# A change to a kernel

A Trainium2 kernel in Tile. Each change is traced through the code before it is run; then its result is given, and at the end why.

## The inputs

From the reference program:

~~~python
D_MODEL = 1024
BATCH = 1
SEQ = 512
DEPTH = 1
CHUNK = 64
NORM_EPS = 1e-6
A_WIDTH = D_MODEL // 2
A_EXPAND = 128
A_HEADS = A_WIDTH // A_EXPAND
A_DV = A_WIDTH // A_HEADS
B_HEADS = 4
B_DK = 64
B_DV = 2 * B_DK
B_QK = B_HEADS * B_DK
B_V = B_HEADS * B_DV
ROPE_BASE = 10000.0
C_HEADS = 4
C_DK = 64
C_DV = 128
C_QK = C_HEADS * C_DK
C_V = C_HEADS * C_DV
GK_RANK = 16
GK_NORMALIZER = 16.0
N_BRANCHES = 3
SPLIT_SIZES = (A_WIDTH, A_WIDTH, A_WIDTH, A_WIDTH,
               B_QK, B_QK, B_V, B_V,
               C_QK, C_QK, C_V, C_V, GK_RANK,
               N_BRANCHES * D_MODEL)
PROJ_WIDTH = int(sum(SPLIT_SIZES))
SPLIT_POINTS = tuple(int(s) for s in np.cumsum(SPLIT_SIZES)[:-1])
FFN_HIDDEN = ((8 * D_MODEL + 3 * 256 - 1) // (3 * 256)) * 256
kernel_name = "hybrid_hgrn2_retnet_gla_gated_trunk"
_drawn_inputs = setup_inputs
def setup_inputs(seed: int = 0) -> dict:
    key = jax.random.key(seed)
    ks = jax.random.split(key, 17)
    f32 = jnp.float32
    nrm = jax.random.normal
    return {
        "x": nrm(ks[0], (BATCH, SEQ, D_MODEL), f32),
        "norm_mix": 1.0 + 0.02 * nrm(ks[1], (DEPTH, D_MODEL), f32),
        "w_in": nrm(ks[2], (DEPTH, D_MODEL, PROJ_WIDTH), f32) * D_MODEL ** -0.5,
        "lb_logits": 0.1 * nrm(ks[3], (DEPTH, A_WIDTH), f32),
        "w_gk_up": nrm(ks[4], (DEPTH, GK_RANK, C_QK), f32) * GK_RANK ** -0.5,
        "b_gk": 0.1 * nrm(ks[5], (DEPTH, C_QK), f32),
        "gn_a": 1.0 + 0.02 * nrm(ks[6], (DEPTH, A_DV), f32),
        "gn_c": 1.0 + 0.02 * nrm(ks[7], (DEPTH, C_DV), f32),
        "w_br_a": nrm(ks[8], (DEPTH, A_WIDTH, D_MODEL), f32) * A_WIDTH ** -0.5,
        "w_br_b": nrm(ks[9], (DEPTH, B_V, D_MODEL), f32) * B_V ** -0.5,
        "w_br_c": nrm(ks[10], (DEPTH, C_V, D_MODEL), f32) * C_V ** -0.5,
        "w_out": nrm(ks[11], (DEPTH, D_MODEL, D_MODEL), f32) * D_MODEL ** -0.5,
        "norm_ffn": 1.0 + 0.02 * nrm(ks[12], (DEPTH, D_MODEL), f32),
        "w_ffn_gate": nrm(ks[13], (DEPTH, D_MODEL, FFN_HIDDEN), f32) * D_MODEL ** -0.5,
        "w_ffn_up": nrm(ks[14], (DEPTH, D_MODEL, FFN_HIDDEN), f32) * D_MODEL ** -0.5,
        "w_ffn_down": nrm(ks[15], (DEPTH, FFN_HIDDEN, D_MODEL), f32) * FFN_HIDDEN ** -0.5,
        "norm_final": 1.0 + 0.02 * nrm(ks[16], (D_MODEL,), f32),
    }
def setup_inputs(seed=0):
    import zlib
    import numpy as np
    out = dict(_drawn_inputs(seed))
    spreads = {}
    factors = {'b_gk': 3.937, 'gn_a': 8.0, 'gn_c': 8.0, 'norm_ffn': 4.331, 'norm_final': 2.857}
    for name, (base, spread) in spreads.items():
        noise = np.random.default_rng([zlib.crc32(name.encode()), seed]).standard_normal(out[name].shape)
        drawn = base * np.exp(spread * noise) if base else spread * noise
        out[name] = __import__('jax').numpy.asarray(drawn.astype(out[name].dtype))
    for name, factor in factors.items():
        out[name] = (out[name] * factor).astype(out[name].dtype)
    return out
~~~

## The kernel

This version passes the check below. Lines that stand in the diff are not repeated here, as marked.

~~~python
import math
from contextlib import ExitStack
import concourse.bass as bass
import concourse.tile as tile
from concourse import mybir
from concourse._compat import with_exitstack
F32 = mybir.dt.float32
F32R = mybir.dt.float32r
U32 = mybir.dt.uint32
AF = mybir.ActivationFunctionType
ALU = mybir.AluOpType
P = 128
L = 512
D = 1024
KT = D // P
NT = L // P
FFN = 2816
FT = FFN // P
EPS = 1e-6
SIZES = (512, 512, 512, 512, 256, 256, 512, 512, 256, 256, 512, 512, 16, 3072)
NAMES = ("a_q", "a_f", "a_i", "a_g", "b_q", "b_k", "b_v", "b_g", "c_q", "c_k", "c_v", "c_g", "c_r", "gates")
OFF = {}
_o = 0
for _n, _s in zip(NAMES, SIZES):
    OFF[_n] = _o
# ... lines 26 to 32 stand in the diff
def trunk_kernel(ctx: ExitStack, tc: tile.TileContext, xT, vecs, w_main, w_v, w_r, w_gk, w_br, w_out, w_gu,
                 w_down, masks, diag, rot, out):
    nc = tc.nc
# ... lines 36 to 43 stand in the diff
    def temp(shape=(P, L), dtype=F32, name="t"):
        return tpool.tile(list(shape), dtype, tag="t", name=name)
    def psj(shape=(P, L)):
# ... lines 47 to 67 stand in the diff
        return (hi[:, :sz].rearrange("p (k n) -> p k n", n=n), lo[:, :sz].rearrange("p (k n) -> p k n", n=n))
    def mm3(ps, ah, al, bh, bl, start, stop):
# ... lines 70 to 78 stand in the diff
            lo = xpool.tile([P, L], F32R, tag=f"xl{kt}", name=f"xl{kt}")
            xw = temp(name="xw")
            nc.vector.tensor_scalar(xw, xs, col(wcol + kt), None, op0=ALU.mult)
# ... lines 82 to 136 stand in the diff
    lbe = cpool.tile([P, 4], F32, tag="lbe", name="lbe")
    lbr = cpool.tile([P, 4], F32, tag="lbr", name="lbr")
    lgt = vec[:, V_LB:V_LB + 4]
    nc.vector.tensor_tensor(lbe, lgt, lgt, op=ALU.subtract)
    nc.scalar.activation(lbe, lbe, AF.Exp)
    nc.vector.reciprocal(lbr, lbe)
    nc.vector.tensor_tensor(lbr, lbr, lbe, op=ALU.mult)
# ... lines 144 to 153 stand in the diff
            v = slot(name="v")
            nc.scalar.activation(v, pss[t], AF.Copy, scale=rcol[:, t:t + 1])
            vs.append(v)
        return vs
    vA = vevac(psA)
    def silu_q(ps, dst):
        z = temp(name="z")
        nc.vector.tensor_tensor(z, ps, R, op=ALU.mult)
        s = temp(name="sg")
        nc.scalar.activation(s, z, AF.Sigmoid)
        nc.gpsimd.tensor_tensor(dst, z, s, op=ALU.mult)
    unitsA = []
    for h in range(4):
        q, k, f = slot(name="qa"), slot(name="ka"), slot(name="fa")
        silu_q(proj(CH["a_q"] + h), q)
        ps = proj(CH["a_f"] + h)
        z = temp(name="z")
        nc.vector.tensor_tensor(z, ps, R, op=ALU.mult)
        s = temp(name="sp")
        nc.scalar.activation(s, z, AF.Sigmoid)
        nc.gpsimd.tensor_scalar(f, s, oml[:, h:h + 1], lbc[:, h:h + 1], op0=ALU.mult, op1=ALU.add)
        s2 = temp(name="sn")
# ... lines 176 to 218 stand in the diff
                            nc.tensor.matmul(ps[:, b, :], lhsT=k[sl, 2 * b * P:(2 * b + 1) * P],
                                             rhs=q[sl, (2 * b + 1) * P:(2 * b + 2) * P], start=True, stop=True)
                        nc.scalar.copy(pt2, ps)
                    else:
                        ps = psm((P, 2, 2 * P))
                        for b in range(2):
                            nc.tensor.matmul(ps[:, b, :], lhsT=k[sl, b * P:(b + 1) * P], rhs=q[sl, 2 * P:],
# ... lines 226 to 233 stand in the diff
                    qv = q.rearrange("p (b two h) -> p b two h", two=2, h=half)[:, :, 1, :]
                    kv = k.rearrange("p (b two h) -> p b two h", two=2, h=half)[:, :, 0, :]
                    nc.vector.tensor_tensor(qv, qv, cv[:, :, 0:1].to_broadcast([P, nb, half]), op=ALU.mult)
                    nc.vector.tensor_tensor(kv, kv, cv[:, :, 1:2].to_broadcast([P, nb, half]), op=ALU.mult)
                    if m < L // 2:
                        new = tt[:, off:off + nb]
                        nc.vector.tensor_tensor(new, cv[:, :, 0], cv[:, :, 1], op=ALU.mult)
# ... lines 241 to 247 stand in the diff
        ps = psm()
        for t in range(NT):
            nc.tensor.matmul(ps[:, t * P:(t + 1) * P], lhsT=vs[t][:, hs], rhs=ptd[:, t, :], start=t == 0, stop=False)
        for b in range(2):
            nc.tensor.matmul(ps[:, (2 * b + 1) * P:(2 * b + 2) * P], lhsT=vs[2 * b][:, hs], rhs=pt2[:, b, :],
                             start=False, stop=False)
# ... lines 254 to 295 stand in the diff
                else:
                    t = temp(name="mt")
# ... lines 298 to 406 stand in the diff
        xr = temp(name="xres")
        nc.scalar.dma_start(xr, xT[:, dt, :])
        ps = psj()
        for kt in range(KT):
            mm3(ps, wh[:, kt, :], wl[:, kt, :], mh[kt], ml[kt], kt == 0, kt == KT - 1)
        h = slot(name="hT")
# ... lines 413 to 420 stand in the diff
        for g in range(2):
            wh, wl = wload(w_gu[g, ft], KT, P)
            ps = psj()
            for kt in range(KT):
                mm3(ps, wh[:, kt, :], wl[:, kt, :], xh[kt], xl[kt], kt == 0, kt == KT - 1)
            pss.append(ps)
        z = temp(name="fz")
        nc.vector.tensor_tensor(z, pss[0], R2, op=ALU.mult)
        nc.scalar.activation(z, z, AF.Silu)
        nc.gpsimd.tensor_tensor(z, z, R2, op=ALU.mult)
        hr = temp(name="hr")
        nc.vector.tensor_tensor(hr, pss[1], z, op=ALU.mult)
# ... lines 433 to 457 stand in the diff
    f32 = np.float32
    def cols(v):
        return v.reshape(-1, P).T
    def tiled(w):
        k, n = w.shape
        return w.reshape(k // P, P, n // P, P).transpose(2, 1, 0, 3)
    x = a["x"][0]
    w_in = a["w_in"][0]
    sec = {n: w_in[:, OFF[n]:OFF[n] + s] for n, s in zip(NAMES, SIZES)}
    def evenodd(w):
        w = w.reshape(D, 4, 32, 2)
        return np.concatenate([w[..., 0].reshape(D, P), w[..., 1].reshape(D, P)], axis=1)
    main = np.concatenate([tiled(w) for w in (sec["a_q"], sec["a_f"], sec["a_g"], evenodd(sec["b_q"]),
                                              evenodd(sec["b_k"]), sec["b_g"], sec["c_q"], sec["c_k"], sec["c_g"],
                                              sec["gates"])])
    w_v = np.stack([sec[n].reshape(4, 2, P, L).transpose(0, 2, 1, 3) for n in ("a_i", "b_v", "c_v")])
    w_r = sec["c_r"].reshape(KT, P, 16).transpose(1, 0, 2)
    w_br = np.stack([a[n][0].reshape(4, P, 4, 2, P).transpose(2, 1, 3, 0, 4) for n in ("w_br_a", "w_br_b", "w_br_c")])
# ... lines 476 to 484 stand in the diff
    lg = np.log(1.0 - 2.0 ** (-5.0 - np.arange(4, dtype=np.float64)))
    pos = np.arange(L, dtype=np.float64) - L // 2
    dq = np.exp(lg[:, None] * pos[None, :])[:, None, :]
    dk = np.exp(-lg[:, None] * pos[None, :])[:, None, :] * 64 ** -0.5
    rot = np.stack([(np.cos(ang) * dq).reshape(P, L), (np.sin(ang) * dq).reshape(P, L),
                    (np.cos(ang) * dk).reshape(P, L), (np.sin(ang) * dk).reshape(P, L)]).astype(f32)
    return {
        "xT": x.reshape(L, KT, P).transpose(2, 1, 0),
        "vecs": vecs,
        "w_main": main.reshape(NCHUNK, P, D),
        "w_v": w_v.reshape(3, 4, P, 1024),
        "w_r": w_r,
        "w_gk": a["w_gk_up"][0],
        "w_br": w_br.reshape(3, 4, P, 1024),
        "w_out": tiled(a["w_out"][0]).reshape(KT, P, D),
        "w_gu": np.stack([tiled(a["w_ffn_gate"][0]), tiled(a["w_ffn_up"][0])]).reshape(2, FT, P, D),
        "w_down": tiled(a["w_ffn_down"][0]),
        "masks": masks,
        "diag": diag,
        "rot": rot,
    }
def kernel(**inputs):
    import numpy as _np
    import concourse.bacc as _bacc
    import concourse.tile as _tile
    from concourse import mybir as _mybir
    from concourse.bass_utils import run_bass_kernel_spmd as _run
    nc = _bacc.Bacc("TRN2", target_bir_lowering=False, num_devices=1)
    arrays, args = {}, []
    for name, a in _layout(inputs).items():
        a = _np.ascontiguousarray(a)
        arrays[f"in_{name}_dram"] = a
        args.append(nc.dram_tensor(f"in_{name}_dram", a.shape, _mybir.dt.from_np(a.dtype), kind="ExternalInput").ap())
    args.append(nc.dram_tensor("out_0_dram", (KT, P, L), F32, kind="ExternalOutput").ap())
    with _tile.TileContext(nc) as tc:
        trunk_kernel(tc, *args)
    r = _run(nc, [arrays], core_ids=[0])
    got = r.results[0]["out_0_dram"]
    return _np.ascontiguousarray(got.reshape(D, L).T).reshape(1, L, D)
~~~

## The check

Each version is built for the chip and then run in the instruction-level simulator with its race detector on. The run must end, and the outputs must be finite and agree with the reference within bounds. A version can fail by a data race, a semaphore race, a deadlock, NaN or inf, wrong values, a read of memory that it has not written, or a refusal by the build. The simulator fills memory that was never written with NaN and refuses most reads of bytes that still belong to an earlier tile. Tile gives a tile its slot at its first write; tiles of one tag take their slots in the order in which the code first writes them, while other ready work may be reordered; a deadlock over slots is found when the kernel is built. The race detector takes semaphore waits and drains, with what follows from them, as order. Queue order serves between TensorE's matmuls and transposes, except in the row-tile case below; on another engine it does not order a compute instruction's write after an earlier compute instruction's read, whatever the distance. It also counts as data races, when nothing orders them, two engines on one PSUM bank and 32-partition quadrant, reads included; two matmuls from different row tiles of one tiling mode into one bank and quadrant; and two Pool instructions in which different Q7 cores both read or both write the same 16 partitions, the cores being counted from each operand's start partition. A wait on an engine's compute instruction covers its earlier compute instructions. Most reads of SBUF or PSUM bytes last written under another tensor's name are refused, padding included.

## Change 1, to the kernel above

~~~diff
--- before.py
+++ after.py
@@ -26,7 +26,7 @@
     _o += _s
 CH = {"a_q": 0, "a_f": 4, "a_g": 8, "b_q": 12, "b_k": 14, "b_g": 16, "c_q": 20, "c_k": 22, "c_g": 24, "gates": 28}
 NCHUNK = 52
-LEVELS = (2, 4, 8, 16, 32)
+LEVELS = (2, 4, 8, 16, 32, 64)
 V_NMIX, V_NFFN, V_NFIN, V_LB, V_BGK, V_GNA, V_GNC = 0, 8, 16, 24, 28, 30, 31
 NVEC = 32
 @with_exitstack
@@ -36,8 +36,8 @@
     cpool = ctx.enter_context(tc.tile_pool(name="cpool", bufs=1))
     xpool = ctx.enter_context(tc.tile_pool(name="xpool", bufs=1))
     wpool = ctx.enter_context(tc.tile_pool(name="wpool", bufs=3))
-    tpool = ctx.enter_context(tc.tile_pool(name="tpool", bufs=8))
-    spool = ctx.enter_context(tc.tile_pool(name="spool", bufs=56))
+    tpool = ctx.enter_context(tc.tile_pool(name="tpool", bufs=9))
+    spool = ctx.enter_context(tc.tile_pool(name="spool", bufs=47))
     psp = ctx.enter_context(tc.tile_pool(name="psp", bufs=4, space=bass.MemoryType.PSUM))
     def slot(shape=(P, L), dtype=F32, name="s"):
         return spool.tile(list(shape), dtype, tag="s", name=name)
@@ -47,21 +47,13 @@
         return psp.tile(list(shape), F32, tag="pj", name="pj", bufs=4)
     def psm(shape=(P, L)):
         return psp.tile(list(shape), F32, tag="pm", name="pm", bufs=4)
-    ones = cpool.tile([P, P], F32, tag="ones", name="ones")
-    nc.vector.memset(ones, 1.0)
-    epsc = cpool.tile([P, 1], F32, tag="epsc", name="epsc")
-    nc.vector.memset(epsc, EPS)
-    vec = cpool.tile([P, NVEC], F32, tag="vec", name="vec")
-    nc.scalar.dma_start(vec, vecs)
-    def col(i):
-        return vec[:, i:i + 1]
     def split(raw, hi, lo):
         nc.scalar.copy(hi, raw)
         nc.vector.tensor_tensor(lo, raw, hi.bitcast(F32), op=ALU.subtract)
     def wload(src, kt, n):
         raw = wpool.tile([P, 1024], F32, tag="wraw", name="wraw", bufs=3)
         hi = wpool.tile([P, 1024], F32R, tag="whi", name="whi", bufs=3)
-        lo = wpool.tile([P, 1024], F32R, tag="wlo", name="wlo", bufs=2)
+        lo = wpool.tile([P, 1024], F32R, tag="wlo", name="wlo", bufs=3)
         sz = kt * n
         nc.sync.dma_start(raw[:, :sz], src)
         split(raw[:, :sz], hi[:, :sz], lo[:, :sz])
@@ -70,9 +62,34 @@
         nc.tensor.matmul(ps, lhsT=ah, rhs=bh, start=start, stop=False)
         nc.tensor.matmul(ps, lhsT=ah, rhs=bl, start=False, stop=False)
         nc.tensor.matmul(ps, lhsT=al, rhs=bh, start=False, stop=stop)
-    def load_split(srcs, wcol, squares):
+    vec = cpool.tile([P, NVEC], F32, tag="vec", name="vec")
+    nc.scalar.dma_start(vec, vecs)
+    ones = cpool.tile([P, P], F32, tag="ones", name="ones")
+    nc.vector.memset(ones, 1.0)
+    mhalf = cpool.tile([P, NT], F32, tag="mhalf", name="mhalf")
+    nc.vector.memset(mhalf, -0.5)
+    def col(i):
+        return vec[:, i:i + 1]
+    def sumsq(ps, sq, first, last):
+        for t in range(NT):
+            nc.tensor.matmul(ps[:, t:t + 1], lhsT=sq[:, t * P:(t + 1) * P], rhs=ones[:, 0:1],
+                             start=first and t == 0, stop=last)
+    def rroot(ps, n, r):
+        nt = ps.shape[1]
+        m = tpool.tile([P, nt], F32, tag="rm", name="rm", bufs=2)
+        nc.vector.tensor_scalar(m, ps, 1.0 / n, EPS, op0=ALU.mult, op1=ALU.add)
+        nc.gpsimd.tensor_tensor(r, m, mhalf[:, :nt], op=ALU.pow)
+    def bcast(r):
+        nt = r.shape[1]
+        rb = temp((P, nt, P), name="rb")
+        nc.vector.tensor_copy(rb, r[:, :, None].to_broadcast([P, nt, P]))
+        ps = psm((P, nt * P))
+        for t in range(nt):
+            nc.tensor.matmul(ps[:, t * P:(t + 1) * P], lhsT=rb[:, t, :], rhs=dg[:, 0, :], start=True, stop=True)
+        return ps
+    def load_split(srcs, wcol):
         his, los = [], []
-        S = temp(name="ssum")
+        ps = psm((P, NT))
         for kt in range(KT):
             xs = srcs(kt)
             hi = xpool.tile([P, L], F32R, tag=f"xh{kt}", name=f"xh{kt}")
@@ -82,55 +99,48 @@
             split(xw, hi, lo)
             his.append(hi)
             los.append(lo)
-            if kt == 0:
-                nc.scalar.activation(S, xs, AF.Square)
-            else:
-                sq = temp(name="sq")
-                nc.scalar.activation(sq, xs, AF.Square)
-                nc.gpsimd.tensor_tensor(S, S, sq, op=ALU.add)
-        return his, los, S
-    def rnorm(S, tag):
-        ps = psm()
-        nc.tensor.matmul(ps, lhsT=ones, rhs=S, start=True, stop=True)
-        sd = temp(name="sd")
-        nc.scalar.activation(sd, ps, AF.Sqrt, bias=epsc, scale=1.0 / D)
-        R = xpool.tile([P, L], F32, tag=tag, name=tag)
-        nc.vector.reciprocal(R, sd)
-        return R
+            sq = temp(name="sq")
+            nc.scalar.activation(sq, xs, AF.Square)
+            sumsq(ps, sq, kt == 0, kt == KT - 1)
+        return his, los, ps
     def xsrc(kt):
         t = temp(name="xraw")
         eng = nc.scalar if kt % 2 else nc.sync
         eng.dma_start(t, xT[:, kt, :])
         return t
-    xh, xl, S1 = load_split(xsrc, V_NMIX, None)
+    w0 = wload(w_v[0, 0], 2, L)
+    xh, xl, ss1 = load_split(xsrc, V_NMIX)
+    dg = cpool.tile([P, 2, P], F32, tag="dg", name="dg")
+    nc.scalar.dma_start(dg, diag)
+    mk = cpool.tile([P, len(LEVELS), 2 * P], U32, tag="mk", name="mk")
+    nc.scalar.dma_start(mk, masks)
     def proj(ch):
         wh, wl = wload(w_main[ch], KT, P)
         ps = psj()
         for kt in range(KT):
             mm3(ps, wh[:, kt, :], wl[:, kt, :], xh[kt], xl[kt], kt == 0, kt == KT - 1)
         return ps
-    def vproj(i):
+    def vproj(i, pre=None):
         pss = [psj() for _ in range(NT)]
         for c in range(4):
-            wh, wl = wload(w_v[i, c], 2, L)
-            for t in range(NT):
-                for k in range(2):
-                    kt = 2 * c + k
-                    s = slice(t * P, (t + 1) * P)
-                    ps = pss[t]
-                    st, sp = kt == 0, kt == KT - 1
-                    nc.tensor.matmul(ps, lhsT=xh[kt][:, s], rhs=wh[:, k, :], start=st, stop=False)
-                    nc.tensor.matmul(ps, lhsT=xl[kt][:, s], rhs=wh[:, k, :], start=False, stop=False)
-                    nc.tensor.matmul(ps, lhsT=xh[kt][:, s], rhs=wl[:, k, :], start=False, stop=sp)
-        return pss
-    psA = vproj(0)
-    R = rnorm(S1, "R")
-    rc_ps = psm((P, NT))
-    for t in range(NT):
-        nc.tensor.matmul(rc_ps[:, t:t + 1], lhsT=S1[:, t * P:(t + 1) * P], rhs=ones[:, 0:1], start=True, stop=True)
+            wh, wl = pre if pre is not None and c == 0 else wload(w_v[i, c], 2, L)
+            order = [(t, k) for t in range(NT) for k in range(2)] if c else [(t, k) for k in range(2) for t in range(NT)]
+            for t, k in order:
+                kt = 2 * c + k
+                s = slice(t * P, (t + 1) * P)
+                ps = pss[t]
+                st, sp = kt == 0, kt == KT - 1
+                nc.tensor.matmul(ps, lhsT=xh[kt][:, s], rhs=wh[:, k, :], start=st, stop=False)
+                nc.tensor.matmul(ps, lhsT=xl[kt][:, s], rhs=wh[:, k, :], start=False, stop=False)
+                nc.tensor.matmul(ps, lhsT=xh[kt][:, s], rhs=wl[:, k, :], start=False, stop=sp)
+            if c < 3:
+                yield None
+        yield pss
+    (psA,) = [p for p in vproj(0, w0) if p is not None]
     rcol = cpool.tile([P, NT], F32, tag="rcol", name="rcol")
-    nc.scalar.activation(rcol, rc_ps, AF.Sqrt, bias=epsc, scale=1.0 / D)
-    nc.vector.reciprocal(rcol, rcol)
+    rroot(ss1, D, rcol)
+    R = xpool.tile([P, L], F32, tag="R", name="R")
+    nc.scalar.copy(R, bcast(rcol))
     lbc = cpool.tile([P, 4], F32, tag="lbc", name="lbc")
     oml = cpool.tile([P, 4], F32, tag="oml", name="oml")
     omk = cpool.tile([P, 4], F32, tag="omk", name="omk")
@@ -144,10 +154,6 @@
     nc.vector.tensor_tensor(lbc, lbr, lbr, op=ALU.subtract)
     nc.vector.tensor_scalar(oml, lbc, -1.0, 1.0, op0=ALU.mult, op1=ALU.add)
     nc.vector.tensor_scalar(omk, oml, 128 ** -0.5, None, op0=ALU.mult)
-    mk = cpool.tile([P, len(LEVELS) + 1, P], U32, tag="mk", name="mk")
-    nc.scalar.dma_start(mk, masks)
-    dg = cpool.tile([P, 2, P], F32, tag="dg", name="dg")
-    nc.scalar.dma_start(dg, diag)
     def vevac(pss):
         vs = []
         for t in range(NT):
@@ -176,43 +182,51 @@
         nc.scalar.activation(s2, z, AF.Sigmoid, scale=-1.0)
         nc.gpsimd.tensor_scalar(k, s2, omk[:, h:h + 1], None, op0=ALU.mult)
         unitsA.append((q, k, f, [(h, slice(0, P))]))
-    def gated(units):
-        res = {}
+    full = slice(0, P)
+    def gated(units, res):
         for q, k, f, heads in units:
             for h, _ in heads:
-                res[h] = (slot((P, NT, P), name="ptd"), slot((P, 2, P), name="pt2"), slot((P, 2, 2 * P), name="pt5"))
-        def tiles(q, k, sl, ps, rows, cols):
-            for t in range(NT):
-                nc.tensor.matmul(ps[rows, t, cols], lhsT=k[sl, t * P + rows.start:t * P + rows.stop],
-                                 rhs=q[sl, t * P + cols.start:t * P + cols.stop], start=True, stop=True)
-        full = slice(0, P)
+                res[h] = (spool.tile([P, NT, P], F32, tag="ptd", name="ptd", bufs=2),
+                          spool.tile([P, 2, P], F32, tag="pt2", name="pt2", bufs=2),
+                          spool.tile([P, 2, 2 * P], F32, tag="pt5", name="pt5", bufs=2))
+                ptd = res[h][0]
         for q, k, f, heads in units:
             for h, sl in heads:
                 ps = psm((P, NT, P))
-                tiles(q, k, sl, ps, full, full)
+                for t in range(NT):
+                    ts = slice(t * P, (t + 1) * P)
+                    nc.tensor.matmul(ps[:, t, :], lhsT=k[sl, ts], rhs=q[sl, ts], start=True, stop=True)
                 nc.vector.tensor_tensor(res[h][0], ps, dg[:, 0:1, :].to_broadcast([P, NT, P]), op=ALU.mult)
         tot = []
         for q, k, f, heads in units:
             nc.vector.tensor_tensor(q, q, f, op=ALU.mult)
-            tot.append((temp(name="tot"), f[:, :]))
+            tot.append((tpool.tile([P, L], F32, tag="tot", name="tot", bufs=2), f[:, :]))
+        yield
         m = 2
         off = 0
         while m <= L:
-            for u, (q, k, f, heads) in enumerate(units):
+            half = m // 2
+            nb = L // m
+            for q, k, f, heads in units:
                 for h, sl in heads:
                     ptd, pt2, pt5 = res[h]
-                    if m <= 32:
-                        ps = psm((P, NT, P))
-                        tiles(q, k, sl, ps, full, full)
-                        lv = LEVELS.index(m)
-                        nc.vector.copy_predicated(ptd, mk[:, lv:lv + 1, :].to_broadcast([P, NT, P]), ps)
-                    elif m <= P:
-                        for b in range(P // m):
-                            rows = slice(b * m, b * m + m // 2)
-                            cols = slice(b * m + m // 2, b * m + m)
-                            ps = psm((P, NT, P))
-                            tiles(q, k, sl, ps, rows, cols)
-                            nc.scalar.copy(ptd[rows, :, cols], ps[rows, :, cols])
+                    if m <= P:
+                        n = P // m
+                        rows = full if m < P else slice(0, half)
+                        ps = psm((P, 2 * P))
+                        for t in range(NT):
+                            rhs = q[sl, t * P:(t + 1) * P].rearrange("p (b two h) -> p b two h", two=2, h=half)[:, :, 1, :]
+                            nc.tensor.matmul(ps[rows, t * 64:(t + 1) * 64].rearrange("p (b h) -> p b h", h=half),
+                                             lhsT=k[sl, t * P + rows.start:t * P + rows.stop], rhs=rhs,
+                                             start=True, stop=True)
+                        dst = ptd.rearrange("p t i -> p (t i)")[rows].rearrange(
+                            "p (b two h) -> p b two h", two=2, h=half)[:, :, 1, :]
+                        src = ps[rows].rearrange("p (b h) -> p b h", h=half)
+                        if m < P:
+                            mask = mk[:, LEVELS.index(m), :].rearrange("p (b h) -> p b h", h=half)
+                            nc.vector.copy_predicated(dst, mask, src)
+                        else:
+                            nc.scalar.copy(dst, src)
                     elif m == 2 * P:
                         ps = psm((P, 2, P))
                         for b in range(2):
@@ -226,8 +240,6 @@
                                              start=True, stop=True)
                         nc.scalar.copy(pt5, ps)
             if m < L:
-                half = m // 2
-                nb = L // m
                 for u, (q, k, f, heads) in enumerate(units):
                     tt, cur = tot[u]
                     cv = cur.rearrange("p (b two) -> p b two", two=2)
@@ -241,7 +253,7 @@
                         tot[u] = (tt, new)
                 off += nb
             m *= 2
-        return res
+            yield
     def pv_gated(pts, vs, h):
         ptd, pt2, pt5 = pts
         hs = slice(h * P, (h + 1) * P)
@@ -254,42 +266,46 @@
         for b in range(2):
             nc.tensor.matmul(ps[:, 2 * P:], lhsT=vs[b][:, hs], rhs=pt5[:, b, :], start=False, stop=b == 1)
         return ps
-    def head_out(ps, gn, gch):
+    def head_out(ps, gn, g, o, h):
         sq = temp(name="osq")
         nc.scalar.activation(sq, ps, AF.Square)
-        ss = psm()
-        nc.tensor.matmul(ss, lhsT=ones, rhs=sq, start=True, stop=True)
-        sd = temp(name="osd")
-        nc.scalar.activation(sd, ss, AF.Sqrt, bias=epsc, scale=1.0 / P)
-        rr = temp(name="orr")
-        nc.vector.reciprocal(rr, sd)
-        o1 = temp(name="o1")
+        ss = psm((P, NT))
+        sumsq(ss, sq, True, True)
+        r = tpool.tile([P, NT], F32, tag="hr", name="hr", bufs=2)
+        rroot(ss, P, r)
+        yield
+        rb = bcast(r)
         if gn is None:
-            nc.vector.tensor_tensor(o1, ps, rr, op=ALU.mult)
+            nc.vector.tensor_tensor(g, g, rb, op=ALU.mult)
         else:
-            nc.vector.scalar_tensor_tensor(o1, ps, gn, rr, op0=ALU.mult, op1=ALU.mult)
-        pg = proj(gch)
-        gg = temp(name="gg")
-        silu_q(pg, gg)
-        nc.gpsimd.tensor_tensor(o1, o1, gg, op=ALU.mult)
+            nc.vector.scalar_tensor_tensor(g, g, gn, rb, op0=ALU.mult, op1=ALU.mult)
+        nc.vector.tensor_tensor(g, g, ps, op=ALU.mult)
         oh, ol = slot(dtype=F32R, name="oh"), slot(dtype=F32R, name="ol")
-        split(o1, oh, ol)
-        return oh, ol
+        split(g, oh, ol)
+        o[h] = (oh, ol)
+        yield
+    def mixer_gated(units, vs, gn, gs, o):
+        step = 2 if len(units) == 4 else 1
+        for u in range(0, len(units), step):
+            pts = {}
+            yield from gated(units[u:u + step], pts)
+            for h in sorted(pts):
+                yield from head_out(pv_gated(pts[h], vs, h), gn, gs[h], o, h)
     mrg = [None] * KT
+    mh, ml = [None] * KT, [None] * KT
     def branch(bi, os, last):
-        mh, ml = [], []
         for dt2 in range(KT // 2):
             wb = wload(w_br[bi, dt2], 8, P)
             for j in range(2):
                 dt = 2 * dt2 + j
                 pg = proj(CH["gates"] + bi * KT + dt)
-                pb = psj()
-                for kt in range(4):
-                    mm3(pb, wb[0][:, 4 * j + kt, :], wb[1][:, 4 * j + kt, :], os[kt][0], os[kt][1], kt == 0, kt == 3)
                 z = temp(name="gz")
                 nc.vector.tensor_tensor(z, pg, R, op=ALU.mult)
                 sg = temp(name="gs")
                 nc.scalar.activation(sg, z, AF.Sigmoid)
+                pb = psj()
+                for kt in range(4):
+                    mm3(pb, wb[0][:, 4 * j + kt, :], wb[1][:, 4 * j + kt, :], os[kt][0], os[kt][1], kt == 0, kt == 3)
                 if mrg[dt] is None:
                     mrg[dt] = slot(name="mrg")
                     nc.vector.tensor_tensor(mrg[dt], pb, sg, op=ALU.mult)
@@ -298,109 +314,138 @@
                     nc.vector.tensor_tensor(t, pb, sg, op=ALU.mult)
                     nc.gpsimd.tensor_tensor(mrg[dt], mrg[dt], t, op=ALU.add)
                 if last:
-                    a, b = slot(dtype=F32R, name="mh"), slot(dtype=F32R, name="ml")
-                    split(mrg[dt], a, b)
-                    mh.append(a)
-                    ml.append(b)
-        return mh, ml
-    def mixer_gated(units, vs, gn, gch):
-        os = [None] * 4
-        step = 2 if len(units) == 4 else 1
-        for u in range(0, len(units), step):
-            us = units[u:u + step]
-            pts = gated(us)
-            for h in sorted(pts):
-                os[h] = head_out(pv_gated(pts[h], vs, h), gn, gch + h)
-        return os
-    oA = mixer_gated(unitsA, vA, col(V_GNA), CH["a_g"])
-    wr_raw = cpool.tile([P, KT, 16], F32, tag="wrr", name="wrr")
-    wr_h = cpool.tile([P, KT, 16], F32R, tag="wrh", name="wrh")
-    wr_l = cpool.tile([P, KT, 16], F32R, tag="wrl", name="wrl")
-    nc.scalar.dma_start(wr_raw, w_r)
-    split(wr_raw, wr_h, wr_l)
-    psr = psj((16, L))
-    for kt in range(KT):
-        mm3(psr, wr_h[:, kt, :], wr_l[:, kt, :], xh[kt], xl[kt], kt == 0, kt == KT - 1)
-    cr = temp((16, L), name="cr")
-    nc.vector.tensor_tensor(cr, psr, R[:16, :], op=ALU.mult)
-    gkw = cpool.tile([16, 2 * P], F32, tag="gkw", name="gkw")
-    nc.scalar.dma_start(gkw, w_gk)
+                    mh[dt], ml[dt] = slot(dtype=F32R, name="mh"), slot(dtype=F32R, name="ml")
+                    split(mrg[dt], mh[dt], ml[dt])
+                yield
+    gA, gB, gC = {}, {}, {}
+    def gproj(name, g):
+        for h in range(4):
+            g[h] = slot(name="gg")
+            silu_q(proj(CH[name] + h), g[h])
+            yield
     unitsC = []
-    for j in range(2):
-        q, k, f = slot(name="qc"), slot(name="kc"), slot(name="fc")
-        ps = psm()
-        nc.tensor.matmul(ps, lhsT=gkw[:, j * P:(j + 1) * P], rhs=cr, start=True, stop=True)
-        z = temp(name="gkz")
-        nc.vector.tensor_scalar(z, ps, col(V_BGK + j), None, op0=ALU.add)
-        ab = temp(name="gka")
-        nc.scalar.activation(ab, z, AF.Abs)
-        nc.scalar.activation(ab, ab, AF.Exp, scale=-1.0)
-        nc.scalar.activation(ab, ab, AF.Ln, bias=ones[:, 0:1])
-        nc.vector.scalar_tensor_tensor(z, z, 0.0, ab, op0=ALU.min, op1=ALU.subtract)
-        nc.scalar.activation(f, z, AF.Exp, scale=1.0 / 16.0)
-        ps = proj(CH["c_q"] + j)
-        nc.vector.scalar_tensor_tensor(q, ps, 64 ** -0.5, R, op0=ALU.mult, op1=ALU.mult)
-        ps = proj(CH["c_k"] + j)
-        nc.vector.tensor_tensor(k, ps, R, op=ALU.mult)
-        unitsC.append((q, k, f, [(2 * j, slice(0, 64)), (2 * j + 1, slice(64, P))]))
-    vC = vevac(vproj(2))
-    oC = mixer_gated(unitsC, vC, col(V_GNC), CH["c_g"])
-    branch(0, oA, False)
-    rt = []
-    for j in range(4):
-        t = slot(name="rot")
-        nc.scalar.dma_start(t, rot[j])
-        rt.append(t)
+    vC = []
+    def c_in():
+        wr_raw = cpool.tile([P, KT, 16], F32, tag="wrr", name="wrr")
+        wr_h = cpool.tile([P, KT, 16], F32R, tag="wrh", name="wrh")
+        wr_l = cpool.tile([P, KT, 16], F32R, tag="wrl", name="wrl")
+        nc.scalar.dma_start(wr_raw, w_r)
+        gkw = cpool.tile([16, 2 * P], F32, tag="gkw", name="gkw")
+        nc.scalar.dma_start(gkw, w_gk)
+        split(wr_raw, wr_h, wr_l)
+        psr = psj((16, L))
+        for kt in range(KT):
+            mm3(psr, wr_h[:, kt, :], wr_l[:, kt, :], xh[kt], xl[kt], kt == 0, kt == KT - 1)
+        cr = temp((16, L), name="cr")
+        nc.vector.tensor_tensor(cr, psr, R[:16, :], op=ALU.mult)
+        yield
+        zs = []
+        for j in range(2):
+            q, k, f = slot(name="qc"), slot(name="kc"), slot(name="fc")
+            unitsC.append((q, k, f, [(2 * j, slice(0, 64)), (2 * j + 1, slice(64, P))]))
+            ps = psj()
+            nc.tensor.matmul(ps, lhsT=gkw[:, j * P:(j + 1) * P], rhs=cr, start=True, stop=True)
+            z = temp(name="gkz")
+            nc.vector.tensor_scalar(z, ps, col(V_BGK + j), None, op0=ALU.add)
+            ab = temp(name="gka")
+            nc.scalar.activation(ab, z, AF.Abs)
+            nc.scalar.activation(ab, ab, AF.Exp, scale=-1.0)
+            nc.scalar.activation(ab, ab, AF.Ln, bias=ones[:, 0:1])
+            nc.vector.scalar_tensor_tensor(z, z, 0.0, ab, op0=ALU.min, op1=ALU.subtract)
+            nc.scalar.activation(f, z, AF.Exp, scale=1.0 / 16.0)
+        for j in range(2):
+            q, k, f, _ = unitsC[j]
+            ps = proj(CH["c_q"] + j)
+            nc.vector.scalar_tensor_tensor(q, ps, 64 ** -0.5, R, op0=ALU.mult, op1=ALU.mult)
+            yield
+            ps = proj(CH["c_k"] + j)
+            nc.vector.tensor_tensor(k, ps, R, op=ALU.mult)
+            yield
+        for p in vproj(2):
+            if p is not None:
+                vC.extend(vevac(p))
+            yield
     qk = []
-    for n, name in ((0, "b_q"), (2, "b_k")):
-        z = []
-        for j in range(2):
-            ps = proj(CH[name] + j)
-            t = temp(name="rz")
-            nc.vector.tensor_tensor(t, ps, R, op=ALU.mult)
-            z.append(t)
-        dst = [slot(name="qb") for _ in range(2)]
-        for j in range(2):
-            a, b, c = temp(name="ra"), temp(name="rb"), temp(name="rc")
-            nc.gpsimd.tensor_tensor(a, z[0], rt[n + j], op=ALU.mult)
-            nc.vector.tensor_tensor(b, z[1], rt[n + 1 - j], op=ALU.mult)
-            nc.vector.tensor_tensor(c, a, b, op=ALU.add if j else ALU.subtract)
-            for h in range(4):
-                r = (h % 2) * 64 + j * 32
-                nc.gpsimd.dma_start(dst[h // 2][r:r + 32, :], c[h * 32:h * 32 + 32, :])
-        qk.append(dst)
-    qB, kB = qk
     vB = []
-    for t, ps in enumerate(vproj(1)):
-        s = tpool.tile([P, 4], F32, tag="vsum", name="vsum", bufs=2)
-        nc.vector.tensor_reduce(s, ps.rearrange("p (h v) -> p h v", h=4), axis=mybir.AxisListType.X, op=ALU.add)
-        nc.vector.tensor_scalar(s, s, rcol[:, t:t + 1], -1.0 / P, op0=ALU.mult, op1=ALU.mult)
-        v = slot(name="vb")
+    def b_in():
+        rt = []
+        for j in range(4):
+            t = slot(name="rot")
+            nc.scalar.dma_start(t, rot[j])
+            rt.append(t)
+        for n, name in ((0, "b_q"), (2, "b_k")):
+            z = []
+            for j in range(2):
+                ps = proj(CH[name] + j)
+                t = temp(name="rz")
+                nc.vector.tensor_tensor(t, ps, R, op=ALU.mult)
+                z.append(t)
+                yield
+            dst = [slot(name="qb") for _ in range(2)]
+            for j in range(2):
+                a, b, c = temp(name="ra"), temp(name="rb"), temp(name="rc")
+                nc.gpsimd.tensor_tensor(a, z[0], rt[n + j], op=ALU.mult)
+                nc.vector.tensor_tensor(b, z[1], rt[n + 1 - j], op=ALU.mult)
+                nc.vector.tensor_tensor(c, a, b, op=ALU.add if j else ALU.subtract)
+                for h in range(4):
+                    r = (h % 2) * 64 + j * 32
+                    nc.gpsimd.dma_start(dst[h // 2][r:r + 32, :], c[h * 32:h * 32 + 32, :])
+            qk.append(dst)
+        for p in vproj(1):
+            if p is not None:
+                for t, ps in enumerate(p):
+                    s = tpool.tile([P, 4], F32, tag="vsum", name="vsum", bufs=2)
+                    nc.vector.tensor_reduce(s, ps.rearrange("p (h v) -> p h v", h=4), axis=mybir.AxisListType.X,
+                                            op=ALU.add)
+                    nc.vector.tensor_scalar(s, s, rcol[:, t:t + 1], -1.0 / P, op0=ALU.mult, op1=ALU.mult)
+                    v = slot(name="vb")
+                    for h in range(4):
+                        hs = slice(h * P, (h + 1) * P)
+                        nc.scalar.activation(v[:, hs], ps[:, hs], AF.Identity, bias=s[:, h:h + 1],
+                                             scale=rcol[:, t:t + 1])
+                    vB.append(v)
+            yield
+    def mixer_b(o):
+        qB, kB = qk
         for h in range(4):
+            sl = slice((h % 2) * 64, (h % 2) * 64 + 64)
+            q, k = qB[h // 2], kB[h // 2]
             hs = slice(h * P, (h + 1) * P)
-            nc.scalar.activation(v[:, hs], ps[:, hs], AF.Identity, bias=s[:, h:h + 1], scale=rcol[:, t:t + 1])
-        vB.append(v)
-    oB = []
-    for h in range(4):
-        sl = slice((h % 2) * 64, (h % 2) * 64 + 64)
-        q, k = qB[h // 2], kB[h // 2]
-        hs = slice(h * P, (h + 1) * P)
-        pts = []
-        for t in range(NT):
-            n = L - t * P
-            ps = psm((P, n))
-            nc.tensor.matmul(ps, lhsT=k[sl, t * P:(t + 1) * P], rhs=q[sl, t * P:], start=True, stop=True)
-            pt = slot((P, n), name="ptb")
-            nc.vector.tensor_tensor(pt[:, :P], ps[:, :P], dg[:, 1, :], op=ALU.mult)
-            if n > P:
-                nc.scalar.copy(pt[:, P:], ps[:, P:])
-            pts.append(pt)
-        po = psm()
-        for t in range(NT):
-            nc.tensor.matmul(po[:, t * P:], lhsT=vB[t][:, hs], rhs=pts[t], start=t == 0, stop=t == NT - 1)
-        oB.append(head_out(po, None, CH["b_g"] + h))
-    branch(2, oC, False)
-    mh, ml = branch(1, oB, True)
+            pts = []
+            for t in range(NT):
+                n = L - t * P
+                ps = psm((P, n))
+                nc.tensor.matmul(ps, lhsT=k[sl, t * P:(t + 1) * P], rhs=q[sl, t * P:], start=True, stop=True)
+                pt = slot((P, n), name="ptb")
+                nc.vector.tensor_tensor(pt[:, :P], ps[:, :P], dg[:, 1, :], op=ALU.mult)
+                if n > P:
+                    nc.scalar.copy(pt[:, P:], ps[:, P:])
+                pts.append(pt)
+                if t == 1:
+                    yield
+            yield
+            po = psm()
+            for t in range(NT):
+                nc.tensor.matmul(po[:, t * P:], lhsT=vB[t][:, hs], rhs=pts[t], start=t == 0, stop=t == NT - 1)
+            yield from head_out(po, None, gB[h], o, h)
+    def weave(mains, side, rate):
+        acc = 0.0
+        done = False
+        for g in mains:
+            for _ in g:
+                acc += rate
+                while acc >= 1.0:
+                    acc -= 1.0
+                    if not done and next(side, StopIteration) is StopIteration:
+                        done = True
+        for _ in side:
+            pass
+    oA, oB, oC = [None] * 4, [None] * 4, [None] * 4
+    weave([gproj("a_g", gA), c_in(), b_in()], mixer_gated(unitsA, vA, col(V_GNA), gA, oA), 1.35)
+    weave([gproj("c_g", gC), gproj("b_g", gB), branch(0, oA, False)], mixer_gated(unitsC, vC, col(V_GNC), gC, oC), 1.75)
+    weave([branch(2, oC, False)], mixer_b(oB), 2.0)
+    for _ in branch(1, oB, True):
+        pass
     hT = []
     def hsrc(dt):
         wh, wl = wload(w_out[dt], KT, P)
@@ -413,8 +458,11 @@
         nc.vector.tensor_tensor(h, ps, xr, op=ALU.add)
         hT.append(h)
         return h
-    xh, xl, S2 = load_split(hsrc, V_NFFN, None)
-    R2 = rnorm(S2, "R")
+    xh, xl, ss2 = load_split(hsrc, V_NFFN)
+    rc2 = cpool.tile([P, NT], F32, tag="rc2", name="rc2")
+    rroot(ss2, D, rc2)
+    R2 = xpool.tile([P, L], F32, tag="R", name="R2")
+    nc.scalar.copy(R2, bcast(rc2))
     hid = []
     for ft in range(FT):
         pss = []
@@ -433,25 +481,47 @@
         a, b = slot(dtype=F32R, name="hh"), slot(dtype=F32R, name="hl")
         split(hr, a, b)
         hid.append((a, b))
-    S3 = temp(name="ssum")
+    HW = L // 2
+    ss3 = [psm((P, 2)) for _ in range(2)]
+    r3 = [cpool.tile([P, 2], F32, tag=f"r3{i}", name=f"r3{i}") for i in range(2)]
+    parts = ((0, 8), (8, 15), (15, 22))
+    def residual(ps, dt, half):
+        cs = slice(half * HW, half * HW + HW)
+        nc.vector.tensor_tensor(hT[dt][:, cs], ps, hT[dt][:, cs], op=ALU.add)
+        sq = temp((P, HW), name="sq")
+        nc.scalar.activation(sq, hT[dt][:, cs], AF.Square)
+        for t in range(2):
+            nc.tensor.matmul(ss3[half][:, t:t + 1], lhsT=sq[:, t * P:(t + 1) * P], rhs=ones[:, 0:1],
+                             start=dt == 0 and t == 0, stop=dt == KT - 1)
     for dt in range(KT):
-        ps = psj()
-        for lo, hi in ((0, 8), (8, 15), (15, 22)):
+        ws = []
+        last = dt == KT - 1
+        if not last:
+            ps = psj()
+        for lo, hi in parts:
             wh, wl = wload(w_down[dt, :, lo:hi, :], hi - lo, P)
-            for kt in range(lo, hi):
-                mm3(ps, wh[:, kt - lo, :], wl[:, kt - lo, :], hid[kt][0], hid[kt][1], kt == 0, kt == FT - 1)
-        nc.vector.tensor_tensor(hT[dt], ps, hT[dt], op=ALU.add)
-        if dt == 0:
-            nc.scalar.activation(S3, hT[dt], AF.Square)
-        else:
-            sq = temp(name="sq")
-            nc.scalar.activation(sq, hT[dt], AF.Square)
-            nc.gpsimd.tensor_tensor(S3, S3, sq, op=ALU.add)
-    R3 = rnorm(S3, "R")
-    for dt in range(KT):
-        y = temp(name="y")
-        nc.vector.scalar_tensor_tensor(y, hT[dt], col(V_NFIN + dt), R3, op0=ALU.mult, op1=ALU.mult)
-        (nc.scalar if dt % 2 else nc.sync).dma_start(out[dt], y)
+            ws.append((wh, wl))
+            if not last:
+                for kt in range(lo, hi):
+                    mm3(ps, wh[:, kt - lo, :], wl[:, kt - lo, :], hid[kt][0], hid[kt][1], kt == 0, kt == FT - 1)
+        if not last:
+            for half in range(2):
+                residual(ps[:, half * HW:half * HW + HW], dt, half)
+            continue
+        for half in range(2):
+            cs = slice(half * HW, half * HW + HW)
+            ps = psj((P, HW))
+            for (lo, hi), (wh, wl) in zip(parts, ws):
+                for kt in range(lo, hi):
+                    mm3(ps, wh[:, kt - lo, :], wl[:, kt - lo, :], hid[kt][0][:, cs], hid[kt][1][:, cs],
+                        kt == 0, kt == FT - 1)
+            residual(ps, dt, half)
+            rroot(ss3[half], D, r3[half])
+            rb = bcast(r3[half])
+            for d in range(KT):
+                y = temp((P, HW), name="y")
+                nc.vector.scalar_tensor_tensor(y, hT[d][:, cs], col(V_NFIN + d), rb, op0=ALU.mult, op1=ALU.mult)
+                (nc.scalar if d % 2 else nc.sync).dma_start(out[d, :, cs], y)
 def _layout(inp):
     import numpy as np
     a = {k: np.asarray(v) for k, v in inp.items()}
@@ -476,9 +546,11 @@
     vecs = np.concatenate([cols(a["norm_mix"][0]), cols(a["norm_ffn"][0]), cols(a["norm_final"]),
                            cols(a["lb_logits"][0]), cols(a["b_gk"][0]), cols(a["gn_a"][0]), cols(a["gn_c"][0])], axis=1)
     jj, ii = np.meshgrid(np.arange(P), np.arange(P), indexing="ij")
-    masks = np.zeros((P, len(LEVELS) + 1, P), np.uint32)
+    masks = np.zeros((P, len(LEVELS), 2 * P), np.uint32)
     for n, m in enumerate(LEVELS):
-        masks[:, n, :] = (jj // m == ii // m) & (jj % m < m // 2) & (ii % m >= m // 2)
+        sel = (jj // m == ii // m) & (jj % m < m // 2)
+        sel = sel.reshape(P, P // m, 2, m // 2)[:, :, 1, :].reshape(P, 64)
+        masks[:, n, :] = np.tile(sel, (1, NT))
     diag = np.stack([(jj == ii), (jj <= ii)], axis=1).astype(f32)
     inv = (f32(1.0) / (f32(10000.0) ** np.linspace(0.0, 1.0, 32, dtype=f32))).astype(f32)
     ang = (np.arange(L, dtype=f32)[None, :] * inv[:, None]).astype(f32).astype(np.float64)
~~~

### Trace

**Step 1. The hunks in order.**
- `LEVELS` gains 64, so `mk` holds six levels.
- `tpool` goes from 8 to 9 buffers and `spool` from 56 to 47. Tags "t" and "s" are affected.
- `wlo` goes from 2 to 3 buffers. `epsc` goes away; `mhalf`, `sumsq`, `rroot` and `bcast` arrive.
- `load_split` accumulates squares in a PSUM tile `ps` of tag "pm". `w0` is loaded early, and `dg` and `mk` load earlier.
- `vproj` becomes a generator. `rcol` and `R` come from `rroot` and `bcast`.
- `gated` becomes a generator with its own tags "ptd", "pt2", "pt5" and "tot". Levels up to 128 use compact 64-column products.
- `head_out`, `mixer_gated`, `branch`, `c_in`, `b_in` and `mixer_b` become generators, interleaved by `weave`.
- The final norm is split into two 256-column halves. `_layout` builds `masks` in the compact form.

**Step 2. SBUF bytes per partition.** Do the new tags fit?
- spool: 47·2048 = 96256, plus 4096 + 2048 + 4096 for ptd, pt2 and pt5, gives 106496.
- tpool: 9·2048 = 18432, tot 4096, and rm, hr and vsum 96, gives 22624.
- wpool: 9·4096 = 36864. xpool: 17·2048 = 34816.
- cpool: vec 128, ones 512, mhalf 16, dg 1024, mk 6·256·4 = 6144, rcol 16, five small tiles 80, wr tiles 1536, gkw 1024, rc2 16, r3 16, gives 10512.

The total is 211312. The Trainium skill's SBUF page gives about 208 KiB usable, about 212,800 bytes. It fits with about 1,500 to spare, and padding the small tiles to 32 bytes adds under 400.

**Step 3. Square sums.** `start=first and t == 0` starts only column 0 at kt=0. Do columns 1 to 3 accumulate onto stale data? By the skill's PSUM page, a first matmul's start flag clears the written bits of the whole bank over the quadrants written. Columns 1 to 3 therefore find clear bits at kt=0 and overwrite; kt=1..7 add. No other matmul touches that bank while `ps` lives. By the written bits, the values are right.

**Step 4. `rroot` and `bcast`.** The vector engine reads `ps` from PSUM and writes `m` to SBUF. The Pool engine reads only `m` and `mhalf`, both in SBUF and both written beforehand. Whether Pool offers `ALU.pow` is something the Trainium skill does not say. In `bcast`, out[m, i] = Σp r[p]·I[p, i] = r[i], with `dg[:, 0, :]` the identity, loaded before the first call. Each later vector instruction has one PSUM tensor input: `rb` or `ps`, never both.

**Step 5. Compact levels.** At m=2, half=1 and n=64: rhs is [K, 64, 1], output 64 columns per t, and dst is [128, 256, 1] matching src and mask. At m=64, half=32: dst, src and mask are [128, 8, 32], and index 5 of `LEVELS` exists. At m=128, `rows` is 0:64, and dst and src are [64, 4, 64]. The mask array is 64 columns tiled four times, 256, as `mk` declares. `ptd` is fully written by the diagonal product first. The shapes agree, and the level at 128 needs no mask because rows 0–63 by columns 64–127 is the entire block.

**Step 6. Weave order.** Is `gs[h]` present when the side reaches it? The first mains give 4 + 9 + 8 = 21 yields, and 21·1.35 allows 28 side steps. Each pair needs 10 + 2·2 = 14, two pairs 28. The first `head_out` comes at side step 11, after main yield 9, while `gA` is filled by yield 4. In PSUM, tag "pj" serves only the mains and at most four are live. Tag "pm" serves the side, with `ps`, `ss` or `rb` live. Tag "t" holds at most two tiles across a yield. No cycle arises there.

**Step 7. Tag "s" in the mixers.** Does 47 suffice?
- After the first weave: C units 6, vC 4, oA 8, qb 4, vB 4, that is 26.
- Second weave near its end (main 16, side 26): vC 4, oA 8, qb 4, vB 4, gC 1, gB 4, oC 6, mrg 8, that is 39.
- Last branch: oB 8, mrg 8, mh and ml 16, that is at most 32.

All stay under 47.

**Step 8. Tag "s" in the feed-forward.** `hsrc` does `h = slot(name="hT")` and `hT.append(h)` for eight dt. All eight stay live, since `residual` reads and rewrites `hT[dt][:, cs]` and the last loop reads `hT[d][:, cs]`. Then `for ft in range(FT)` does `a, b = slot(dtype=F32R, name="hh"), slot(dtype=F32R, name="hl")` and `hid.append((a, b))`. FT = 2816 // 128 = 22, so 44 slots.

Could an early pair be released before the last is written? Every down accumulation over `parts` reads kt = 0..21, and the chain is repeated for dt = 0..7. The pair `hid[0]` is read until dt=7, which comes after all 22 pairs exist. No release comes earlier.

The live count is 8 + 44 = 52. The old pool had 56; the new one has 47. The ptd, pt2 and pt5 tiles moved to tags of their own, which does not help these 52.

With hT holding 8, ft=0..18 take 38, giving 46. At ft=19, `a` takes the 47th and `b` finds none. Its slot can only come from a `hid` pair or an `hT` tile. The `hid` tiles are freed by down products that need ft=19..21, and `hT` by the final output that needs those products. The wait is circular on every schedule, because tiles of one tag are first written in code order.

**Step 9. Remaining places.** The final part at dt=7 holds three weight pairs in `ws`, and the weight tags have three buffers each. `ss3` keeps two "pm" slots, and each half's `bcast` takes one more, within four. `r3`, `y` and the output slices cover 0:256 and 256:512. Nothing there precedes step 8.

**Step 10. Weighing.** Pow on Pool is an unconfirmed operand rule. The slot shortage is certain: 52 tiles of tag "s" must be live together and 47 exist. Since a deadlock over slots is found while the kernel is built, the forecast is a deadlock at the feed-forward's twentieth hidden chunk, before anything is simulated.

Verdict before the run: it deadlocks (chance of passing: 3 in 100).

### Result

The version deadlocked.

~~~text
DeadlockException: Deadlock detected!
Tile hl_5995 (needed by I-5997, InstTensorTensor from kernel.py::52) is waiting for a slot of tag 's' of pool 'spool' (bufs=47); all of that tag's slots are held by hT_4202, hT_4249, hT_4296, hT_4343, hT_4390, hT_4437, hT_4484, hT_4531, hh_4626, hh_4698, hh_4770, hh_4842, hh_4914, hh_4986, hh_5058, hh_5130, hh_5202, hh_5274, hh_5346, hh_5418, hh_5490, hh_5562, hh_5634, hh_5706, hh_5778, hh_5850, hh_5922, hh_5994, hl_4627, hl_4699, hl_4771, hl_4843, hl_4915, hl_4987, hl_5059, hl_5131, hl_5203, hl_5275, hl_5347, hl_5419, hl_5491, hl_5563, hl_5635, hl_5707, hl_5779, hl_5851, hl_5923.
Tile whi_6433 (needed by I-6436, InstTensorCopy from kernel.py::51) is waiting for a slot of tag 'whi' (without tag= or offset=, a tile's tag is its name) of pool 'wpool' (bufs=3); all of that tag's slots are held by whi_6205, whi_6300, whi_6395.
Tile wraw_6527 (needed by I-6530, InstDMACopy from kernel.py::58) is waiting for a slot of tag 'wraw' (without tag= or offset=, a tile's tag is its name) of pool 'wpool' (bufs=3); all of that tag's slots are held by wraw_6432, wraw_6462, wraw_6489.
If the tiles on a line above must be live at the same time, raise bufs= for their tag or give some of them another tag.
  line 591, in kernel: with _tile.TileContext(nc) as tc:
~~~

## Why change 1 failed

Another version passed the same check. Against the failing version (the hunks that bear on the fault; 7 others are left out):

~~~diff
--- before.py
+++ after.py
@@ -37,7 +37,9 @@
     xpool = ctx.enter_context(tc.tile_pool(name="xpool", bufs=1))
     wpool = ctx.enter_context(tc.tile_pool(name="wpool", bufs=3))
     tpool = ctx.enter_context(tc.tile_pool(name="tpool", bufs=9))
-    spool = ctx.enter_context(tc.tile_pool(name="spool", bufs=47))
+    spool = ctx.enter_context(tc.tile_pool(name="spool", bufs=44))
+    mix = ExitStack()
+    mpool = mix.enter_context(tc.tile_pool(name="mpool", bufs=2))
     psp = ctx.enter_context(tc.tile_pool(name="psp", bufs=4, space=bass.MemoryType.PSUM))
     def slot(shape=(P, L), dtype=F32, name="s"):
         return spool.tile(list(shape), dtype, tag="s", name=name)
@@ -446,6 +448,7 @@
     weave([branch(2, oC, False)], mixer_b(oB), 2.0)
     for _ in branch(1, oB, True):
         pass
+    mix.close()
     hT = []
     def hsrc(dt):
         wh, wl = wload(w_out[dt], KT, P)
@@ -463,6 +466,7 @@
     rroot(ss2, D, rc2)
     R2 = xpool.tile([P, L], F32, tag="R", name="R2")
     nc.scalar.copy(R2, bcast(rc2))
+    hpool = ctx.enter_context(tc.tile_pool(name="hpool", bufs=12))
     hid = []
     for ft in range(FT):
         pss = []
@@ -478,7 +482,8 @@
         nc.gpsimd.tensor_tensor(z, z, R2, op=ALU.mult)
         hr = temp(name="hr")
         nc.vector.tensor_tensor(hr, pss[1], z, op=ALU.mult)
-        a, b = slot(dtype=F32R, name="hh"), slot(dtype=F32R, name="hl")
+        a = slot(dtype=F32R, name="hh")
+        b = hpool.tile([P, L], F32R, tag="h", name="hl") if ft < 12 else slot(dtype=F32R, name="hl")
         split(hr, a, b)
         hid.append((a, b))
     HW = L // 2
~~~

`hid.append((a, b))` keeps every hidden pair alive. Each down accumulation over `parts` reads kt 0 to 21 and repeats for every `dt`, so no pair can be released before all 22 exist. The eight `hT` tiles also stay alive for `residual` and the final output. Tag "s" therefore needs 8 + 44 = 52 slots at once, and the change cut `spool` from 56 to 47.

The message lists 8 `hT`, 20 `hh` and 19 `hl` tiles, which is 47. The low half of ft = 19, `hl_5995`, finds no slot. Every holder waits on down products that need that tile. The waits on `whi` and `wraw` are likely downstream of this.

In the passing kernel the 56 slots covered the 52. The repair places the first 12 `hl` tiles in `hpool`, so tag "s" needs 8 + 22 + 10 = 40 of 44 slots. `mix.close()` ends the mixer pool before `hpool` opens, and `hpool` takes 24576 bytes; the hunks printed here do not show which tiles `mpool` held. This is a cure: the live tiles now all have slots.

The deciding rule, that tiles alive together each need a slot of their tag, is stated by the message; the arithmetic comes from the code.

On a chip. The build stops while the instructions are being ordered, so no program exists and nothing reaches a chip.

The trace in hindsight. Step 8 decided it: 46 slots after ft = 18, `hh` takes the 47th, `hl` of ft = 19 waits, exactly as the message lists. The recounts hold: 211312 bytes in step 2, 28 side steps in step 6, 39 and at most 32 slots in step 7. Step 4 left open whether Pool takes `ALU.pow`; the deadlock does not answer that, and the printed hunks do not show that line of the passing version. The deadlock alone settles nothing about the square sums of step 3; the lines of `sumsq` are not among the hunks shown.

To carry over. When a change cuts a pool's `bufs`, count the tiles of that tag alive together in every later phase that shares it, here 8 `hT` plus 44 hidden halves, and not just in the phase being rewritten.
